# A change to a kernel

A Trainium2 kernel in Tile. Each change is traced through the code before it is run; then its result is given, and at the end why.

## The inputs

From the reference program:

~~~python
D_MODEL = 4096
BATCH = 1
SEQ = 256
DEPTH = 1
N_META = 16
ATTN_HEADS = 16
HEAD_DIM = 128
D_ATTN = ATTN_HEADS * HEAD_DIM
D_CONV = D_MODEL - D_ATTN
CONV_GROUPS = 16
CONV_WIDTH = 3
D_MIX = D_ATTN + D_CONV
D_IN = 4 * D_ATTN + 4 * D_CONV
Q_BLOCK = 128
EPS = 1e-6
kernel_name = "hymba_stickbreak_shortconv_hybrid"
_drawn_inputs = setup_inputs
def setup_inputs(seed: int = 0) -> dict:
    key = jax.random.key(seed)
    ks = jax.random.split(key, 10)
    f32 = jnp.float32
    x = jax.random.normal(ks[0], (BATCH, SEQ, D_MODEL), f32)
    meta_tokens = jax.random.normal(ks[1], (N_META, D_MODEL), f32)
    norm_g = 1.0 + 0.01 * jax.random.normal(ks[2], (DEPTH, D_MODEL), f32)
    w_in = jax.random.normal(ks[3], (DEPTH, D_MODEL, D_IN), f32) * (D_MODEL ** -0.5)
    conv_w = jax.random.normal(ks[4], (DEPTH, CONV_WIDTH, D_CONV), f32) * (CONV_WIDTH ** -0.5)
    attn_norm_g = 1.0 + 0.01 * jax.random.normal(ks[5], (DEPTH, D_ATTN), f32)
    conv_norm_g = 1.0 + 0.01 * jax.random.normal(ks[6], (DEPTH, D_CONV), f32)
    w_out = jax.random.normal(ks[7], (DEPTH, D_MIX, D_MODEL), f32) * (D_MIX ** -0.5)
    final_norm_g = 1.0 + 0.01 * jax.random.normal(ks[8], (D_MODEL,), f32)
    return {"x": x, "meta_tokens": meta_tokens, "norm_g": norm_g, "w_in": w_in,
            "conv_w": conv_w, "attn_norm_g": attn_norm_g, "conv_norm_g": conv_norm_g,
            "w_out": w_out, "final_norm_g": final_norm_g}
def setup_inputs(seed=0):
    import zlib
    import numpy as np
    out = dict(_drawn_inputs(seed))
    spreads = {}
    factors = {'norm_g': 4.176, 'attn_norm_g': 8.0, 'conv_norm_g': 8.0, 'final_norm_g': 5.659}
    for name, (base, spread) in spreads.items():
        noise = np.random.default_rng([zlib.crc32(name.encode()), seed]).standard_normal(out[name].shape)
        drawn = base * np.exp(spread * noise) if base else spread * noise
        out[name] = __import__('jax').numpy.asarray(drawn.astype(out[name].dtype))
    for name, factor in factors.items():
        out[name] = (out[name] * factor).astype(out[name].dtype)
    return out
~~~

## The kernel

This version passes the check below. Parts that the changes do not touch are left out, as marked.

~~~python
import math
from contextlib import ExitStack
import concourse.bass as bass
import concourse.tile as tile
from concourse import mybir
from concourse._compat import with_exitstack
F32 = mybir.dt.float32
F32R = mybir.dt.float32r
I32 = mybir.dt.int32
AF = mybir.ActivationFunctionType
ALU = mybir.AluOpType
AX = mybir.AxisListType
P = 128
D = 4096
KC = D // P
# ... lines 16 to 22 stand in the diff
GROUPS = 8
EPS = 1e-6
ZW = 416
NEG = -1.0e30
SEED = float(0x5F1FFFF9)
NA = 2.38924456
# ... lines 29 to 35 stand in the diff
    nc = tc.nc
    const = ctx.enter_context(tc.tile_pool(name="const", bufs=1))
    wk = ctx.enter_context(tc.tile_pool(name="wk", bufs=1))
    wp = ctx.enter_context(tc.tile_pool(name="wp", bufs=4))
    wp.tile([P, 48], F32, name="pad_w", bufs=1)
# ... lines 41 to 49 stand in the diff
    nc.vector.memset(ones, 1.0 / P)
    warm = bank("warm")
    for _ in range(WARM):
        nc.tensor.matmul(out=warm[:, :P], lhsT=ones, rhs=ones, start=True, stop=True)
    pt = const.tile([P, NPAR], F32, name="pt")
    nc.sync.dma_start(out=pt, in_=par)
# ... lines 56 to 105 stand in the diff
            where[i] = w2[c2]
            c2 += 1
    mixd = [dp.tile([P, 4, SEQ], F32, name=f"mixd{g}") for g in range(GROUPS - 1)]
    ident = const.tile([P, P], F32, name="ident")
    nc.vector.memset(ident, 0.0)
    nc.gpsimd.affine_select(out=ident, in_=ident, pattern=[[-1, P]], compare_op=ALU.not_equal, fill=1.0,
                            base=0, channel_multiplier=1)
    eight = const.tile([P, META], F32, name="eight")
    nc.vector.memset(eight, 1.0)
    nc.gpsimd.affine_select(out=eight, in_=eight, pattern=[[-8, META]], compare_op=ALU.is_ge, fill=0.0,
                            base=0, channel_multiplier=1)
    nc.gpsimd.affine_select(out=eight, in_=eight, pattern=[[8, META]], compare_op=ALU.is_ge, fill=0.0,
# ... lines 118 to 120 left out
    a3 = const.tile([META, P], F32, name="a3")
    nc.vector.memset(a3, 0.0)
    zmask = const.tile([P, L], F32, name="zmask")
    nc.vector.memset(zmask, 0.0)
    nc.gpsimd.affine_select(out=zmask[:, L - P:], in_=zmask[:, L - P:], pattern=[[-1, P]],
# ... lines 126 to 130 left out
    rstd = const.tile([P, L], F32, name="rstd")
# ... lines 132 to 136 left out
    def rsqrt_raw(src, n, eps, x, y, t):
        v = nc.vector
        v.tensor_scalar(out=x, in0=src, scalar1=eps, scalar2=None, op0=ALU.add)
        v.tensor_scalar(out=y.bitcast(I32), in0=x.bitcast(I32), scalar1=-0.5, scalar2=SEED,
                        op0=ALU.mult, op1=ALU.add)
        v.tensor_tensor(out=t, in0=y, in1=y, op=ALU.mult)
        v.tensor_tensor(out=t, in0=t, in1=x, op=ALU.mult)
        v.scalar_tensor_tensor(out=y, in0=t, scalar=-NA, in1=y, op0=ALU.add, op1=ALU.mult)
        v.scalar_tensor_tensor(out=t, in0=y, scalar=NB * NB, in1=y, op0=ALU.mult, op1=ALU.mult)
        v.tensor_tensor(out=t, in0=t, in1=x, op=ALU.mult)
        v.scalar_tensor_tensor(out=t, in0=t, scalar=-10.0 / 3.0, in1=t, op0=ALU.add, op1=ALU.mult)
        v.scalar_tensor_tensor(out=y, in0=t, scalar=5.0, in1=y, op0=ALU.add, op1=ALU.mult)
        return y
    def small(nm):
        return [wk.tile([P, 4], F32, tag=f"sm{i}", name=f"{nm}{i}") for i in range(3)]
    xctx = ExitStack()
    xp = xctx.enter_context(tc.tile_pool(name="xp", bufs=1, side="right"))
    xs = [xp.tile([P, 4, 2, XROW], F32R, name=f"xs{j}") for j in range(8)]
# ... lines 155 to 161 stand in the diff
        for i in range(parts):
            c = slice(2 * i // parts, 2 * (i + 1) // parts)
            nc.sync.dma_start(out=t[:, c, :], in_=xt[:, 2 * j + c.start:2 * j + c.stop, :])
        xr[j] = t
    def prep_x(j, parts=1):
        t = xr.pop(j)
        x = xs[j // 2][:, 2 * (j % 2):2 * (j % 2) + 2, :, :L]
        for i in range(2):
            g = pt[:, G0 + 2 * j + i:G0 + 2 * j + i + 1]
            if i or parts == 2:
                nc.vector.tensor_scalar(out=t[:, i, :], in0=t[:, i, :], scalar1=g, scalar2=None, op0=ALU.mult)
            else:
                nc.scalar.mul(out=t[:, i, :], in_=t[:, i, :], mul=g)
            if parts == 2:
                nc.scalar.copy(out=x[:, i, 0, :], in_=t[:, i, :])
                nc.vector.tensor_tensor(out=x[:, i, 1, :], in0=t[:, i, :], in1=x[:, i, 0, :].bitcast(F32), op=ALU.subtract)
# ... lines 178 to 183 stand in the diff
        v = nc.gpsimd
        v.tensor_tensor(out=f[:, 0, :], in0=a21, in1=a22, op=ALU.add)
# ... lines 186 to 208 stand in the diff
            if p[1] < 8:
                r, c = divmod(p[1], 4)
                nc.sync.dma_start(out=t, in_=xin[r * P:(r + 1) * P, c * 1024:(c + 1) * 1024])
            else:
                nc.sync.dma_start(out=t[:, :512], in_=xm)
        elif p[0] == "m":
            nc.sync.dma_start(out=t.rearrange("p (a b) -> p a b", a=4), in_=mixd[p[1]])
        elif i < 2:
            for h in range(2):
                nc.sync.dma_start(out=t[:, 512 * h:512 * h + 512], in_=where[i][:, 512 * h:512 * h + 512])
                if i == 0 and h == 0:
                    nc.sync.dma_start(out=xr[0][:, 1:, :], in_=xt[:, 1:2, :])
# ... lines 221 to 241 stand in the diff
            nc.scalar.activation(out=t[:, :w], in_=t[:, :w], func=AF.Square, accum_out=sq9[:, p[1]:p[1] + 1])
            return
        if p[0] == "m":
            t = raws.pop(i).rearrange("p (a b) -> p a b", a=4)
            h, lo = mixh[p[1]], mixl[p[1]]
# ... lines 247 to 276 stand in the diff
        s = 0 if b < 2 else META - 2
        o = ps[:, s:L]
# ... lines 279 to 324 stand in the diff
    def run_tasks(i):
        ready = [t for t in tasks if t[0] <= i]
        for t in ready:
            tasks.remove(t)
        for t in sorted(ready, key=lambda t: t[0]):
            t[1](*t[2])
    V, A, G, T = nc.vector, nc.scalar, nc.gpsimd, nc.tensor
    def finish_stats():
        sst = wk.tile([P, 4], F32, tag="sm3", name="sst")
        V.tensor_reduce(out=sst[:, 0:1], in_=sq9[:, 0:4], axis=AX.X, op=ALU.add)
        V.tensor_reduce(out=sst[:, 1:2], in_=sq9[:, 4:8], axis=AX.X, op=ALU.add)
        V.tensor_copy(out=sst[:, 2:3], in_=sq9[:, 8:9])
        rep = wk.tile([P, 3, P], F32, tag="u2", name="rep", bufs=2)
        for i in range(3):
            V.tensor_scalar(out=rep[:, i, :], in0=ones, scalar1=sst[:, i:i + 1], scalar2=None, op0=ALU.mult)
        ss = bank("ss_x")
        T.matmul(out=ss[:, :META], lhsT=rep[:, 2, :], rhs=eight, start=True, stop=True)
        T.matmul(out=ss[:, META:META + P], lhsT=rep[:, 0, :], rhs=ident, start=True, stop=True)
        T.matmul(out=ss[:, META + P:L], lhsT=rep[:, 1, :], rhs=ident, start=True, stop=True)
        m = wk.tile([P, L], F32, tag="zm", name="xmean")
        V.tensor_scalar(out=m, in0=ss[:, :L], scalar1=1.0 / 32.0, scalar2=None, op0=ALU.mult)
        x, y, t = (wk.tile([P, L], F32, tag=q, name=f"st{q}", bufs=2 if q == "u2" else 1) for q in ("u2", "zl", "kT1"))
        u = rsqrt_raw(m, L, EPS, x, y, t)
        V.tensor_scalar(out=rstd, in0=u, scalar1=RS, scalar2=None, op0=ALU.mult)
        V.tensor_scalar(out=sst[:, :2], in0=sst[:, :2], scalar1=1.0 / D, scalar2=None, op0=ALU.mult)
        u = rsqrt_raw(sst[:, :2], 2, EPS, *(q[:, :2] for q in small("rt")))
        V.tensor_scalar(out=rt, in0=u, scalar1=RS, scalar2=None, op0=ALU.mult)
        V.tensor_scalar(out=rq, in0=rt, scalar1=1.0 / math.sqrt(P), scalar2=None, op0=ALU.mult)
        V.tensor_tensor(out=rt2, in0=rt, in1=rt, op=ALU.mult)
# ... lines 354 to 356 left out
    def blocks(dst, src, n):
        d = dst.rearrange("p (c x) -> p c x", c=n)
        s = src.rearrange("p (c x) -> p c x", c=n)
        for i in range(4):
            for j in range(4):
                o = d[32 * j:32 * j + 32, :, 32 * i:32 * i + 32]
                x = s[32 * i:32 * i + 32, :, 32 * j:32 * j + 32]
                if (i + j) % 2:
# ... lines 365 to 378 stand in the diff
            y = wk.tile([P, 416], F32, tag="zs", name=f"yv{u}")
            V.transpose(out=y[:, :L + META], in_=vt[:, :L + META])
            vv = wk.tile([P, 2 * P], F32, tag=f"vv{u % 2}", name=f"vv{u}")
            blocks(vv, y[:, :2 * P], 2)
            v3 = wk.tile([META, P], F32, tag=f"v3{u % 2}", name=f"v3{u}")
# ... lines 384 to 462 stand in the diff
    def silu(g, q):
        z = gr[g][q][1]
        s = wk.tile([P, 2, 2, P], F32, tag="u2", name=f"sg{q}{g}", bufs=2)
        for t in range(2):
            A.activation(out=s[:, t], in_=z[:, t], func=AF.Sigmoid, scale=rt[:, t:t + 1])
            G.tensor_tensor(out=z[:, t], in0=z[:, t], in1=s[:, t], op=ALU.mult)
    def conv_out(g):
        bb, z = gr[g]["c"]
# ... lines 471 to 475 left out
    def norm(g, q):
        y = gr[g][q][1]
        f = 0 if q == "h" else 4
        ss = wk.tile([P, 4], F32, tag="sm3", name=f"ss{q}{g}")
        j = wk.tile([P, P], F32, tag="junk", name=f"j{q}{g}")
        for t in range(2):
            for u in range(2):
                A.activation(out=j, in_=y[:, t, u], func=AF.Square, scale=(rt if q == "h" else rt2)[:, t:t + 1],
                             accum_out=ss[:, 2 * u + t:2 * u + t + 1])
        V.tensor_scalar(out=ss, in0=ss, scalar1=1.0 / P, scalar2=None, op0=ALU.mult)
        r = rsqrt_raw(ss, 4, EPS, *small(f"n{q}{g}_"))
        V.tensor_tensor(out=ss, in0=r, in1=fac[:, f:f + 4], op=ALU.mult)
        for t in range(2):
            for u in range(2):
                A.mul(out=y[:, t, u], in_=y[:, t, u], mul=ss[:, 2 * u + t:2 * u + t + 1])
    def mix_t(g, q, u, o):
        y = gr[g][q][1]
        for t in range(2):
            T.transpose(out=o[:, t * P:(t + 1) * P], in_=y[:, t, u], identity=ident)
    def mix_out(g, q, us, o):
        m0 = 0 if q == "h" else 2
        gc = AG0 if q == "h" else CG0
        for i, u in enumerate(us):
            p = o[:, i * SEQ:(i + 1) * SEQ]
            gn = pt[:, gc + 2 * g + u:gc + 2 * g + u + 1]
            if g < GROUPS - 1:
                m = wk.tile([P, SEQ], F32, tag="u2", name=f"mf{q}{g}_{u}", bufs=2)
                A.mul(out=m, in_=p, mul=gn)
                A.dma_start(out=mixd[g][:, m0 + u, :], in_=m)
            else:
# ... lines 506 to 523 stand in the diff
        V.scalar_tensor_tensor(out=zm[:, :144], in0=z[:, :144], scalar=rq[:, 0:1], in1=zmask[:, P:],
                               op0=ALU.mult, op1=ALU.add)
        V.scalar_tensor_tensor(out=zm[:, 144:], in0=z[:, 144:ZW], scalar=rq[:, 1:2], in1=zmask,
                               op0=ALU.mult, op1=ALU.add)
        l = wk.tile([P, 448], F32, tag="zl", name=f"zl{g}_{u}")[:, :ZW]
        A.activation(out=l, in_=zm, func=AF.Abs)
        A.activation(out=l, in_=l, func=AF.Tanh, scale=0.5)
        A.activation(out=l, in_=l, func=AF.Ln, scale=0.5, bias=half)
        gr[g]["z", u] = zm, l
    def weights(g, u):
        zm, l = gr[g].pop(("z", u))
        s = wk.tile([P, 416], F32, tag="zs", name=f"zs{g}_{u}")
        V.scalar_tensor_tensor(out=s, in0=zm, scalar=0.0, in1=l, op0=ALU.max, op1=ALU.subtract)
        for c, n in ((0, 144), (144, L)):
            V.tensor_tensor_scan(out=l[:, c:c + n][:, ::-1], data0=one.broadcast_to([P, n]),
                                 data1=s[:, c:c + n][:, ::-1], initial=0.0, op0=ALU.mult, op1=ALU.add)
        V.tensor_tensor(out=s, in0=zm, in1=l, op=ALU.subtract)
        za = wk.tile([P, 448], F32, tag="zm", name=f"za{g}_{u}")
        G.memset(za[:, 3 * P:], 0.0)
        a = za[:, P:3 * P].rearrange("p (a b) -> p a b", a=2)
        A.activation(out=a, in_=s[:, :288].rearrange("p (a b) -> p a b", a=2)[:, :, :P], func=AF.Exp)
        A.activation(out=za[:, :P], in_=s[:, 272:400], func=AF.Exp)
        A.activation(out=za[:, 3 * P:3 * P + META], in_=s[:, P:P + META], func=AF.Exp)
        A.activation(out=za[:, 3 * P + 32:3 * P + 32 + META], in_=s[:, 400:], func=AF.Exp)
        gr[g]["za", u] = za
    def trans(g, u):
        za = gr[g].pop(("za", u))
        y = wk.tile([P, 448], F32, tag="zl", name=f"ya{g}_{u}")
        V.transpose(out=y, in_=za)
        blocks(at[:, P:], y[:, :3 * P], 3)
        V.tensor_copy(out=at[:META, P - META:P], in_=y[96:96 + META, 400:416])
        V.tensor_copy(out=a3[:, P - META:], in_=y[96:96 + META, 432:448])
    def po_mm(g, u, o):
        vv, v3 = hd[2 * g + u, "v"]
        T.matmul(out=o[:, :P], lhsT=at[:, 2 * P:3 * P], rhs=vv[:, :P], start=True, stop=False)
        T.matmul(out=o[:, :P], lhsT=at[:, :P], rhs=vv[:, P:], start=False, stop=True)
        T.matmul(out=o[:, P:SEQ], lhsT=at[:, 3 * P:], rhs=vv[:, :P], start=True, stop=False)
        T.matmul(out=o[:, P:SEQ], lhsT=at[:, P:2 * P], rhs=vv[:, P:], start=False, stop=False)
        T.matmul(out=o[:, P:SEQ], lhsT=a3, rhs=v3, start=False, stop=True)
# ... lines 563 to 617 stand in the diff
    def load_res(nb):
        c, w = cols(nb)
        for t in range(2):
            nc.sync.dma_start(out=res[t][:, c:c + w], in_=xin[t * P:(t + 1) * P, c:c + w])
        f = fgs["pool"].tile([P, 512], F32, tag="fg", name=f"fg{nb}", bufs=2)
        nc.sync.dma_start(out=f[:, :w], in_=fg[:, c:c + w].broadcast_to([P, w]))
        fgs[nb] = f
    def mm_out(i, ts):
        _, nb, kc = pieces[i]
        wh, wl = splits[i]
        _, w = cols(nb)
# ... lines 629 to 635 stand in the diff
                h = wh[:, kk * w:(kk + 1) * w]
                lo = wl[:, kk * w:(kk + 1) * w]
                o = psum["o", nb, t][:, :w]
                mh = mixh[m // 4][:, m % 4, t * P:(t + 1) * P]
                ml = mixl[m // 4][:, m % 4, t * P:(t + 1) * P]
                T.matmul(out=o, lhsT=ml, rhs=h, start=m == 0, stop=False)
                T.matmul(out=o, lhsT=mh, rhs=h, start=False, stop=False)
                T.matmul(out=o, lhsT=mh, rhs=lo, start=False, stop=m == UNITS - 1)
    def out_block(nb, t):
        c, w = cols(nb)
# ... lines 646 to 652 stand in the diff
            V.tensor_tensor(out=acc[t], in0=acc[t], in1=sqs[t], op=ALU.add)
        if nb == 7:
            V.tensor_scalar(out=acc[t], in0=acc[t], scalar1=1.0 / D, scalar2=EPS, op0=ALU.mult, op1=ALU.add)
    def finish(t):
        x, xb, y, ys, u = (const.tile([P, 1], F32, name=f"fin{t}_{i}") for i in range(5))
        v = nc.vector
        v.scalar_tensor_tensor(out=x, in0=sqs[t], scalar=1.0 / D, in1=acc[t], op0=ALU.mult, op1=ALU.add)
        v.tensor_scalar(out=y.bitcast(I32), in0=x.bitcast(I32), scalar1=-0.5, scalar2=SEED,
                        op0=ALU.mult, op1=ALU.add)
        v.tensor_scalar(out=xb, in0=x, scalar1=NB * NB, scalar2=None, op0=ALU.mult)
        v.tensor_scalar(out=u, in0=y, scalar1=y, scalar2=x, op0=ALU.mult, op1=ALU.mult)
        v.tensor_scalar(out=y, in0=u, scalar1=-NA, scalar2=y, op0=ALU.add, op1=ALU.mult)
        v.tensor_scalar(out=u, in0=y, scalar1=y, scalar2=xb, op0=ALU.mult, op1=ALU.mult)
        v.tensor_scalar(out=ys, in0=y, scalar1=RS, scalar2=None, op0=ALU.mult)
        v.tensor_scalar(out=u, in0=u, scalar1=-10.0 / 3.0, scalar2=u, op0=ALU.add, op1=ALU.mult)
        v.tensor_scalar(out=u, in0=u, scalar1=5.0, scalar2=ys, op0=ALU.add, op1=ALU.mult)
        c = 0
        for w, eng in ((256, v), (512, nc.scalar), (1024, v), (1024, nc.scalar), (1280, v)):
            r = res[t][:, c:c + w]
            if eng is v:
                v.tensor_scalar(out=r, in0=r, scalar1=u, scalar2=None, op0=ALU.mult)
            else:
                nc.scalar.mul(out=r, in_=r, mul=u)
            nc.sync.dma_start(out=out[t * P:(t + 1) * P, c:c + w], in_=r)
            c += w
    load_x0 = wk.tile([P, 2, L], F32, tag="cq", name="xr0")
    nc.sync.dma_start(out=load_x0[:, :1, :], in_=xt[:, :1, :])
    xr[0] = load_x0
# ... lines 681 to 691 stand in the diff
            load(loaded)
            loaded += 1
        while halved < min(i + SPLITS + ahead + 1, n):
            split(halved)
            halved += 1
        if i < 0:
            continue
# ... lines 699 to 712 stand in the diff
            _, nb, kc = p
            final = nb == 8
            mm_out(i, (0,) if final else (0, 1))
            if kc == 3:
                load_res(nb)
            if kc == (15 if nb < 7 else 7):
                for t in (0,) if final else (0, 1):
                    out_block(nb, t)
        run_tasks(i)
    assert not tasks
    finish(0)
    for i in range(n - 8, n):
        mm_out(i, (1,))
    out_block(8, 1)
    finish(1)
def _w1(w_in, np):
    w = w_in.reshape(KC, P, 8, HEADS, P).transpose(2, 3, 1, 0, 4)
# ... lines 730 to 760 stand in the diff
    import concourse.bacc as bacc
    from concourse.bass_utils import run_bass_kernel_spmd
    x = np.ascontiguousarray(np.asarray(inputs["x"])[0])
    meta = np.asarray(inputs["meta_tokens"])
    w_in = np.asarray(inputs["w_in"])[0]
    w_out = np.asarray(inputs["w_out"])[0]
    xt = np.concatenate([meta, x], axis=0).T.reshape(KC, P, L).transpose(1, 0, 2)
    w1 = _w1(w_in, np)
    w = w_out.reshape(2, GROUPS, 2, P, D).transpose(1, 0, 2, 3, 4).reshape(UNITS, P, D)
    wide = w[:, :, :3584].reshape(16, 2, P, 7, 512).transpose(3, 0, 2, 1, 4).reshape(112, P, 1024)
    thin = w[:, :, 3584:].reshape(8, 4, P, 2, 256).transpose(3, 0, 2, 1, 4).reshape(16, P, 1024)
    w2 = np.concatenate([wide, thin], axis=0)
    par = np.concatenate([
        np.asarray(inputs["norm_g"])[0].reshape(KC, P).T,
        np.asarray(inputs["conv_w"])[0].reshape(3, HEADS, P).transpose(2, 1, 0).reshape(P, 48),
        np.asarray(inputs["attn_norm_g"])[0].reshape(HEADS, P).T,
        np.asarray(inputs["conv_norm_g"])[0].reshape(HEADS, P).T,
    ], axis=1)
    arrays = {
        "xt": np.ascontiguousarray(xt),
        "xin": x,
        "xm": np.ascontiguousarray(meta.reshape(P, 512)),
        "par": np.ascontiguousarray(par),
        "fg": np.ascontiguousarray(np.asarray(inputs["final_norm_g"]).reshape(1, D)),
# ... lines 785 to 788 left out
    args = [nc.dram_tensor(n, a.shape, mybir.dt.from_np(a.dtype), kind="ExternalInput").ap()
            for n, a in arrays.items()]
    o = nc.dram_tensor("out", (SEQ, D), F32, kind="ExternalOutput").ap()
# ... lines 792 to 794 left out
    return r.results[0]["out"].reshape(1, SEQ, D)
~~~

## The check

Each version is built for the chip and then run in the instruction-level simulator with its race detector on. The run must end, and the outputs must be finite and agree with the reference within bounds. A version can fail by a data race, a semaphore race, a deadlock, NaN or inf, wrong values, a read of memory that it has not written, or a refusal by the build. The simulator fills memory that was never written with NaN and refuses most reads of bytes that still belong to an earlier tile. Tile gives a tile its slot at its first write; tiles of one tag take their slots in the order in which the code first writes them, while other ready work may be reordered; a deadlock over slots is found when the kernel is built.

## Change 1, to the kernel above

~~~diff
--- before.py
+++ after.py
@@ -16,7 +16,7 @@
 SEQ = 256
 META = 16
 L = SEQ + META
-XROW = 272
+XROW = 320
 HEADS = 16
 UNITS = 32
 UNITS_PER = 16
@@ -29,7 +29,8 @@
 NB = 0.703952253
 RS = -0.375 * NB
 WARM = 10
-LOADS, SPLITS = 4, 3
+LOADS, SPLITS, RING = 8, 5, 6
+SJ = (4, 6, 8, 10, 12, 14)
 G0, CW0, AG0, CG0, NPAR = 0, 32, 80, 96, 112
 @with_exitstack
 def kernel_body(ctx, tc, xt, xin, xm, par, fg, w1, w2, out):
@@ -41,9 +42,10 @@
     pp = ctx.enter_context(tc.tile_pool(name="pp", bufs=1, space=bass.MemoryType.PSUM))
     dp = ctx.enter_context(tc.tile_pool(name="dp", bufs=1, space=bass.MemoryType.DRAM))
     turn = [0]
-    def bank(nm, i=7):
+    hd = {}
+    def bank(nm, i=None):
         if i is None:
-            i = turn[0] % 8
+            i = turn[0] % 8 if "w_out" in hd else 4 + turn[0] % 4
             turn[0] += 1
         return pp.tile([P, 512], F32, tag=f"b{i}", name=nm)
     ones = wk.tile([P, P], F32, tag="zl", name="ones")
@@ -56,50 +58,29 @@
     pieces = []
     ends = {}
     fin = {}
-    for j in range(KC // 2):
-        pieces.append(("s", j))
+    ms = [("m", g) for g in range(GROUPS - 1)]
     for g in range(GROUPS):
-        if g == 0:
-            plan = [((1, b), (1, 1, 1, 1)) for b in (2, 3, 0, 1)]
-        elif g < GROUPS - 1:
-            plan = [((2 * g + (i // 2) % 2 if i < 4 else 2 * g + (i - 4) // 2, (2, 3, 2, 3, 0, 1, 0, 1)[i]), (2, 2))
-                    for i in range(8)]
-        else:
-            plan = [((2 * g + (i // 2) % 2 if i < 4 else 2 * g + (i - 4) // 2, (2, 3, 2, 3, 0, 1, 1)[i]),
-                     (1, 1, 2) if i in (1, 3) else (2, 2)) for i in range(7)]
-        counts = []
-        for blk, ns in plan:
-            done = 0
-            for n in ns:
-                counts.append([(blk, done + r) for r in range(n)])
-                done += n
-        for j, ps in enumerate(counts):
-            pieces.append(("A", g, j))
-            pieces.append(("B", g, j))
-            for blk, kc in ps:
-                pieces.append(("p", blk, kc))
-                if kc == 3:
-                    ends.setdefault(g, []).append(len(pieces) - 1)
-            pieces.append(("T", g, j))
-            pieces.append(("U", g, j))
-            if g == 0 and j < 7:
-                for q in {2: (2, 3), 4: (5, 6)}.get(j, (j + (j > 2) + (j > 4),)):
-                    pieces.append(("x", q))
+        for j in range(KC // 2):
+            pieces += [(q, g, j) for q in ("ABTU" if g and j in SJ else "AB")]
+            if g == 0 and 4 <= j < 13:
+                pieces.append(("x", j - 4))
         fin[g] = len(pieces) - 1
-    last = ("p", (UNITS_PER - 1, 0))
-    ms = [("m", g) for g in range(GROUPS - 1)]
-    pieces += [last + (0,), last + (1,), last + (2,), ms[0], last + (3,), ms[1]]
-    ends[GROUPS - 1].append(len(pieces) - 2)
+        for u, b in ((0, 0), (0, 1), (1, 0), (1, 1), (0, 2), (0, 3), (1, 2), (1, 3)):
+            for kc in range(4):
+                pieces.append(("p", (2 * g + u, b), kc))
+            ends.setdefault(g, []).append(len(pieces) - 1)
+            if g == GROUPS - 1 and b == 2 + u:
+                pieces += ms[2 * u:2 * u + 2]
     n1 = len(pieces)
     for nb in range(9):
         for kc in range(16 if nb < 7 else 8):
             pieces.append(("o", nb, kc))
-            if nb == 0 and kc % 2 == 0 and 2 + kc // 2 < GROUPS - 1:
-                pieces.append(ms[2 + kc // 2])
+            if nb == 0 and kc in (5, 6, 8):
+                pieces.append(ms[4 + (kc - 4) // 2])
     n = len(pieces)
     where, c1, c2 = {}, 0, 0
     for i, p in enumerate(pieces):
-        if p[0] in "spAB":
+        if p[0] in "pAB":
             where[i] = w1[c1]
             c1 += 1
         elif p[0] == "o":
@@ -155,7 +136,7 @@
     xp.tile([P, 40], F32, name="pad_x")
     sctx = ExitStack()
     sp = sctx.enter_context(tc.tile_pool(name="sp", bufs=1))
-    S = [sp.tile([P, 2, 4, P], F32R, name=f"sum{j}") for j in range(16)]
+    S = {j: sp.tile([P, 2, 4, P], F32R, name=f"sum{j}") for j in SJ}
     xr = {}
     def load_x(j, parts=1):
         t = wk.tile([P, 2, L], F32, tag="cb" if j % 2 else "cq", name=f"xr{j}")
@@ -178,6 +159,8 @@
         if parts == 1:
             nc.scalar.copy(out=x[:, :, 0, :], in_=t)
             nc.vector.tensor_tensor(out=x[:, :, 1, :], in0=t, in1=x[:, :, 0, :].bitcast(F32), op=ALU.subtract)
+        if j not in SJ:
+            return
         a11, a21 = t[:, 0, META:META + P], t[:, 0, META + P:]
         a12, a22 = t[:, 1, META:META + P], t[:, 1, META + P:]
         f = wk.tile([P, 4, P], F32, tag="u2", name=f"sf{j}", bufs=2)
@@ -186,23 +169,22 @@
         v.tensor_tensor(out=f[:, 2, :], in0=a11, in1=a21, op=ALU.subtract)
         v.tensor_tensor(out=f[:, 1, :], in0=f[:, 0, :], in1=a11, op=ALU.subtract)
         v.tensor_tensor(out=f[:, 3, :], in0=a12, in1=f[:, 1, :], op=ALU.subtract)
-        return f
-    def prep_s(j, f):
         nc.scalar.copy(out=S[j][:, 0], in_=f)
         nc.vector.tensor_tensor(out=S[j][:, 1], in0=f, in1=S[j][:, 0].bitcast(F32), op=ALU.subtract)
     mixh, mixl = [], []
-    def open_mix():
-        sctx.close()
-        mixp = ctx.enter_context(tc.tile_pool(name="mixp", bufs=1))
-        mixh.extend(mixp.tile([P, 4, SEQ], F32R, name=f"mixh{g}") for g in range(GROUPS))
-        mixl.extend(mixp.tile([P, 4, SEQ], F32R, name=f"mixl{g}") for g in range(GROUPS))
+    def open_mix(g0):
+        if g0 == 0:
+            sctx.close()
+        mixp = ctx.enter_context(tc.tile_pool(name=f"mixp{g0}", bufs=1))
+        mixh.extend(mixp.tile([P, 4, SEQ], F32R, name=f"mixh{g}") for g in range(g0, g0 + 4))
+        mixl.extend(mixp.tile([P, 4, SEQ], F32R, name=f"mixl{g}") for g in range(g0, g0 + 4))
     raws, splits, keep = {}, {}, {}
     def load(i):
         p = pieces[i]
         if p[0] in "TU":
             return
-        if p[0] == "s" and p[1] > 0:
-            load_x(p[1])
+        if p[:2] == ("A", 0) and p[2] > 0:
+            load_x(p[2])
         t = wp.tile([P, 1024], F32, tag="raw", name=f"raw{i}", bufs=5)
         raws[i] = t
         if p[0] == "x":
@@ -221,21 +203,11 @@
         else:
             nc.sync.dma_start(out=t, in_=where[i])
     sums = {}
-    def sum_t(g, j, a, b):
-        t = wp.tile([P, 1024], F32, tag="tt", name=f"t{g}_{j}", bufs=2)
-        nc.gpsimd.tensor_tensor(out=t[:, :512], in0=a[:, :512], in1=b[:, 512:], op=ALU.subtract)
-        nc.gpsimd.tensor_tensor(out=t[:, 512:], in0=a[:, 512:], in1=b[:, 512:], op=ALU.subtract)
-        return t
-    def sum_u(g, j, a, b, t):
-        u = wp.tile([P, 1024], F32, tag="tt", name=f"u{g}_{j}", bufs=2)
-        nc.gpsimd.tensor_tensor(out=u[:, 512:], in0=a[:, 512:], in1=t[:, :512], op=ALU.add)
-        nc.gpsimd.tensor_tensor(out=u[:, :512], in0=u[:, 512:], in1=b[:, :512], op=ALU.subtract)
-        return u
     def split(i):
         p = pieces[i]
-        if p[0] == "s":
-            f = prep_x(p[1], 2 if p[1] == 0 else 1)
-        w, parts = 1024, 2 if i < 2 else 1
+        if p[:2] == ("A", 0):
+            prep_x(p[2], 2 if p[2] == 0 else 1)
+        parts = 2 if i < 2 else 1
         if p[0] == "x":
             t = raws.pop(i)
             w = 1024 if p[1] < 8 else 512
@@ -247,30 +219,30 @@
             nc.scalar.copy(out=h, in_=t)
             nc.vector.tensor_tensor(out=lo, in0=t, in1=h.bitcast(F32), op=ALU.subtract)
             return
-        if p[0] in "TU":
-            t = sums.pop(p)
-        else:
-            t = raws.pop(i)
-        if p[0] == "B":
-            a = sums.pop(("A",) + p[1:])
-            tt = sum_t(p[1], p[2], a, t)
-            sums[("T",) + p[1:]] = tt
-            sums[("U",) + p[1:]] = sum_u(p[1], p[2], a, t, tt)
-            w = 512
-        elif p[0] == "A":
-            sums[p] = t
+        t = sums.pop(p) if p[0] in "TU" else raws.pop(i)
+        two = p[0] in "AB" and p[1] and p[2] in SJ
+        w = 512 if two and p[0] == "B" else 1024
         if i in keep:
             h, lo = keep[i]
         else:
-            h = wp.tile([P, 1024], F32R, tag="wh", name=f"wh{i}", bufs=4)
-            lo = wp.tile([P, 1024], F32R, tag="wl", name=f"wl{i}", bufs=4)
+            h = wp.tile([P, 1024], F32R, tag="wh", name=f"wh{i}", bufs=RING)
+            lo = wp.tile([P, 1024], F32R, tag="wl", name=f"wl{i}", bufs=RING)
         for q in range(parts):
             c = slice(q * w // parts, (q + 1) * w // parts)
             nc.scalar.copy(out=h[:, c], in_=t[:, c])
             nc.vector.tensor_tensor(out=lo[:, c], in0=t[:, c], in1=h[:, c].bitcast(F32), op=ALU.subtract)
         splits[i] = (h, lo)
-        if p[0] == "s":
-            prep_s(p[1], f)
+        if two and p[0] == "A":
+            sums[p] = t
+        elif two:
+            a = sums.pop(("A",) + p[1:])
+            s = wp.tile([P, 1024], F32, tag="tt", name=f"t{i}", bufs=1)
+            for q in range(2):
+                c = slice(512 * q, 512 * q + 512)
+                nc.vector.tensor_tensor(out=s[:, c], in0=a[:, c], in1=t[:, 512:], op=ALU.subtract)
+            nc.vector.tensor_tensor(out=a[:, 512:], in0=a[:, 512:], in1=s[:, :512], op=ALU.add)
+            nc.vector.tensor_tensor(out=a[:, :512], in0=t[:, :512], in1=a[:, 512:], op=ALU.subtract)
+            sums[("T",) + p[1:]], sums[("U",) + p[1:]] = s, a
     psum = {}
     def mm_k(ps, b, k, h, lo):
         x = xs[k // 4][:, k % 4, :, :L]
@@ -279,46 +251,51 @@
         nc.tensor.matmul(out=o, lhsT=h, rhs=x[:, 0, s:], start=k == 0, stop=False)
         nc.tensor.matmul(out=o, lhsT=h, rhs=x[:, 1, s:], start=False, stop=False)
         nc.tensor.matmul(out=o, lhsT=lo, rhs=x[:, 0, s:], start=False, stop=k == KC - 1)
-    def mm_p(i, j, a, h, lo):
-        first, final = pieces[i][2] == 0, pieces[i][2] == 15
-        o = psum["P", j]
-        nc.tensor.matmul(out=o, lhsT=a[1], rhs=h, start=first, stop=False)
+    def mm_p(key, j, a, h, lo):
+        o = psum[key]
+        last = left[key] == 1
+        nc.tensor.matmul(out=o, lhsT=a[1], rhs=h, start=key not in begun, stop=False)
+        begun.add(key)
         nc.tensor.matmul(out=o, lhsT=a[0], rhs=h, start=False, stop=False)
-        nc.tensor.matmul(out=o, lhsT=a[0], rhs=lo, start=False, stop=final)
+        nc.tensor.matmul(out=o, lhsT=a[0], rhs=lo, start=False, stop=last)
+        left[key] -= 1
+    begun, left = set(), {}
+    D11, D12, D21, D22, P1, P5, P7, P6 = range(8)
+    def works(i):
+        _, g, j = pieces[i]
+        lo_, hi_ = slice(0, 512), slice(512, 1024)
+        def a(t, kk):
+            k = 2 * j + kk
+            return [xs[k // 4][:, k % 4, q, META + t * P:META + (t + 1) * P] for q in range(2)]
+        if g == 0 or j not in SJ:
+            return {"A": ((D11, a(0, 0), lo_), (D21, a(1, 0), lo_), (D12, a(0, 1), hi_), (D22, a(1, 1), hi_)),
+                    "B": ((D11, a(0, 1), lo_), (D21, a(1, 1), lo_), (D12, a(0, 0), hi_), (D22, a(1, 0), hi_))}
+        def s(q):
+            return [S[j][:, 0, q - 1], S[j][:, 1, q - 1]]
+        return {"A": ((P1, a(0, 0), lo_), (D12, s(4), hi_)), "B": ((D11, a(0, 1), lo_),),
+                "T": ((P5, s(1), lo_), (P7, s(3), hi_)), "U": ((D21, a(1, 1), lo_), (P6, s(2), hi_))}
+    for i, p in enumerate(pieces):
+        if p[0] in "ABTU":
+            for q, _, _ in works(i)[p[0]]:
+                left[p[1], q] = left.get((p[1], q), 0) + 1
     def mm_in(i):
         p = pieces[i]
         if p[0] in "xm":
             return
         wh, wl = splits.pop(i)
-        if p[0] == "s":
-            if p[1] == 0:
-                for b in range(4):
-                    psum[0, b] = bank(f"s{b}", 3 + b)
-            for kk in range(8):
-                c = slice(kk * P, (kk + 1) * P)
-                mm_k(psum[0, kk % 4], kk % 4, 2 * p[1] + kk // 4, wh[:, c], wl[:, c])
-            return
         if p[0] == "p":
             _, (u, b), kc = p
             if kc == 0:
-                psum[u, b] = bank(f"mm{u}_{b}", None if (u, b) == (UNITS_PER - 1, 0) else 7)
+                psum[u, b, "p"] = bank(f"mm{u}_{b}")
             for kk in range(8):
                 c = slice(kk * P, (kk + 1) * P)
-                mm_k(psum[u, b], b, kc * 8 + kk, wh[:, c], wl[:, c])
+                mm_k(psum[u, b, "p"], b, kc * 8 + kk, wh[:, c], wl[:, c])
             return
-        _, g, j = p
-        lo_, hi_ = slice(0, 512), slice(512, 1024)
-        def a(t, kk):
-            k = 2 * j + kk
-            return [xs[k // 4][:, k % 4, q, META + t * P:META + (t + 1) * P] for q in range(2)]
-        def s(q):
-            return [S[j][:, 0, q - 1], S[j][:, 1, q - 1]]
-        work = {"A": ((1, a(0, 0), lo_), (3, s(4), hi_)), "B": ((2, a(0, 1), lo_),),
-                "T": ((5, s(1), lo_), (7, s(3), hi_)), "U": ((4, a(1, 1), lo_), (6, s(2), hi_))}[p[0]]
-        for q, st, c in work:
-            if j == 0:
-                psum["P", q] = bank(f"P{q}_{g}", q - 1)
-            mm_p(i, q, st, wh[:, c], wl[:, c])
+        for q, st, c in works(i)[p[0]]:
+            key = p[1], q
+            if key not in begun:
+                psum[key] = bank(f"P{q}_{p[1]}", q)
+            mm_p(key, p[2], st, wh[:, c], wl[:, c])
     tasks = []
     def later(at, fn, *args):
         tasks.append((at, fn, args))
@@ -365,14 +342,13 @@
                     V.tensor_copy(out=o, in_=x)
                 else:
                     A.copy(out=o, in_=x)
-    hd = {}
     cy = {}
     def k_block(u, src):
         kt = wk.tile([P, L], F32, tag=f"kT{u % 2}", name=f"kT{u}")
         V.tensor_tensor(out=kt, in0=src, in1=rstd, op=ALU.mult)
         hd[u, "k"] = kt
     def v_block(u, src, at_):
-        vt = wk.tile([P, 448], F32, tag="zm", name=f"vt{u}")
+        vt = wk.tile([P, L + META], F32, tag="vt", name=f"vt{u}")
         G.memset(vt[:, L:L + META], 0.0)
         V.tensor_tensor(out=vt[:, :L], in0=src, in1=rstd, op=ALU.mult)
         def vtrans():
@@ -384,79 +360,53 @@
             for i in range(4):
                 A.copy(out=v3[:, 32 * i:32 * i + 32], in_=y[32 * i:32 * i + META, 2 * P:2 * P + 32])
             hd[u, "v"] = (vv, v3)
-        if at_ is None:
-            vtrans()
-        else:
-            later(at_, vtrans)
+        later(at_, vtrans)
     def c_block(u, src):
-        c = wk.tile([P, 416], F32, tag="zs", name=f"cc{u}")[:, :SEQ + 2]
-        if u > 1:
-            V.tensor_tensor(out=c, in0=src, in1=rstd[:, META - 2:], op=ALU.mult)
-        else:
-            A.copy(out=c, in_=src)
+        c = wk.tile([P, SEQ + 2], F32, tag="cc", name=f"cc{u}")
+        V.tensor_tensor(out=c, in0=src, in1=rstd[:, META - 2:], op=ALU.mult)
         hd[u, "c"] = c
     def h_block(u, src, at_):
         c = hd.pop((u, "c"))
         V.tensor_tensor(out=c, in0=src, in1=c, op=ALU.mult)
         def conv():
-            for _ in range(1 if u > 1 else 2):
-                V.tensor_tensor(out=c, in0=c, in1=rstd[:, META - 2:], op=ALU.mult)
+            V.tensor_tensor(out=c, in0=c, in1=rstd[:, META - 2:], op=ALU.mult)
             y = wk.tile([P, SEQ], F32, tag=f"cy{u % 2}", name=f"cy{u}")
             w = [pt[:, CW0 + 3 * u + i:CW0 + 3 * u + i + 1] for i in range(3)]
             V.tensor_scalar(out=y, in0=c[:, 0:SEQ], scalar1=w[0], scalar2=None, op0=ALU.mult)
             V.scalar_tensor_tensor(out=y, in0=c[:, 1:SEQ + 1], scalar=w[1], in1=y, op0=ALU.mult, op1=ALU.add)
             V.scalar_tensor_tensor(out=y, in0=c[:, 2:SEQ + 2], scalar=w[2], in1=y, op0=ALU.mult, op1=ALU.add)
             cy[u] = y
-        if at_ is None:
-            hd[u, "conv"] = conv
-        else:
-            later(at_, conv)
+        later(at_, conv)
     def plain_block(u, b, e):
-        ps = psum.pop((u, b))
+        ps = psum.pop((u, b, "p"))
         if b == 0:
             k_block(u, ps[:, :L])
         elif b == 1:
-            v_block(u, ps[:, :L], e + 4)
+            v_block(u, ps[:, :L], e + 4 if u % 2 == 0 else e + 2)
         elif b == 2:
             c_block(u, ps[:, META - 2:L])
         else:
-            h_block(u, ps[:, META - 2:L], e + (1 if u > 1 else 4))
-    first = {}
-    def keep_first():
-        for b, tag in ((0, "kT0"), (1, "cq"), (2, "cb")):
-            t = wk.tile([P, 1024 if b else L], F32, tag=tag, name=f"first{b}")
-            w = SEQ + 2 if b == 2 else L
-            A.copy(out=t[:, :w], in_=psum.pop((0, b))[:, L - w:L])
-            first[b] = t[:, :w]
-        hd[0, "c"] = first[2]
-        h_block(0, psum.pop((0, 3))[:, META - 2:L], None)
-    def scale_first():
-        kt = first[0]
-        V.tensor_tensor(out=kt, in0=kt, in1=rstd, op=ALU.mult)
-        hd[0, "k"] = kt
-        v_block(0, first[1], None)
-        hd[0, "conv"]()
+            h_block(u, ps[:, META - 2:L], e + 1)
     gr = {}
-    def evict_1(g):
+    def evict_sums(g):
         cq = wk.tile([P, 2, 512], F32, tag="cq", name=f"cq{g}")
         cb = wk.tile([P, 2, 512], F32, tag="cb", name=f"cb{g}")
-        u = wk.tile([P, 512], F32, tag="u2", name=f"u{g}", bufs=2)
-        A.copy(out=u, in_=psum["P", 1])
-        A.copy(out=cb[:, 0], in_=psum["P", 3])
-        V.tensor_tensor(out=cq[:, 0], in0=psum["P", 2], in1=u, op=ALU.add)
-        gr[g] = dict(cq=cq, cb=cb, u=u)
-    def evict_2(g):
+        gr[g] = dict(cq=cq, cb=cb)
+        if g == 0:
+            return
+        p1, p5, p7, p6 = (psum.pop((g, q)) for q in (P1, P5, P7, P6))
+        A.copy(out=cq[:, 0], in_=p1)
+        V.tensor_tensor(out=cb[:, 0], in0=p6, in1=cq[:, 0], op=ALU.add)
+        V.tensor_tensor(out=cq[:, 1], in0=p7, in1=cb[:, 0], op=ALU.add)
+        V.scalar_tensor_tensor(out=cb[:, 0], in0=p5, scalar=-1.0, in1=cb[:, 0], op0=ALU.mult, op1=ALU.add)
+        V.scalar_tensor_tensor(out=cb[:, 1], in0=p5, scalar=-1.0, in1=cq[:, 1], op0=ALU.mult, op1=ALU.add)
+    def evict(g):
         s = gr[g]
-        V.tensor_tensor(out=s["cq"][:, 1], in0=psum["P", 7], in1=s["u"], op=ALU.add)
-    def evict_3(g):
-        s = gr[g]
-        cq, cb, u = s["cq"], s["cb"], s.pop("u")
-        V.tensor_tensor(out=cq[:, 1], in0=psum["P", 6], in1=cq[:, 1], op=ALU.add)
-        V.tensor_tensor(out=u, in0=psum["P", 6], in1=u, op=ALU.add)
-        V.scalar_tensor_tensor(out=u, in0=psum["P", 5], scalar=-1.0, in1=u, op0=ALU.mult, op1=ALU.add)
-        V.tensor_tensor(out=cb[:, 0], in0=cb[:, 0], in1=u, op=ALU.add)
-        V.scalar_tensor_tensor(out=cb[:, 1], in0=psum["P", 5], scalar=-1.0, in1=cq[:, 1], op0=ALU.mult, op1=ALU.add)
-        V.scalar_tensor_tensor(out=cq[:, 1], in0=psum["P", 4], scalar=-1.0, in1=cq[:, 1], op0=ALU.mult, op1=ALU.add)
+        for q, d in ((D11, s["cq"][:, 0]), (D21, s["cq"][:, 1]), (D12, s["cb"][:, 0]), (D22, s["cb"][:, 1])):
+            if g:
+                V.tensor_tensor(out=d, in0=psum.pop((g, q)), in1=d, op=ALU.add)
+            else:
+                A.copy(out=d, in_=psum.pop((g, q)))
         for c, q in (("cq", "h"), ("cb", "c")):
             v = s[c].rearrange("p t (u w x) -> p t u w x", u=2, w=2)
             s[q] = v[:, :, :, 0, :], v[:, :, :, 1, :]
@@ -506,18 +456,18 @@
                 h, lo = mixh[g][:, m0 + u, :], mixl[g][:, m0 + u, :]
                 A.mul(out=h, in_=p, mul=gn)
                 V.scalar_tensor_tensor(out=lo, in0=p, scalar=gn, in1=h.bitcast(F32), op0=ALU.mult, op1=ALU.subtract)
-    def q_t(g, i=7):
+    def q_t(g):
         q = gr[g]["h"][0]
-        o = bank(f"qT{g}", i)
+        o = bank(f"qT{g}")
         for u in range(2):
             for t in range(2):
                 c = (2 * u + t) * P
                 T.transpose(out=o[:, c:c + P], in_=q[:, t, u], identity=ident)
         A.copy(out=q, in_=o.rearrange("p (u t x) -> p t u x", u=2, t=2))
-    def scores(g, u, i=7):
+    def scores(g, u):
         q = gr[g]["h"][0]
         kt = hd[2 * g + u, "k"]
-        z = bank(f"z{g}_{u}", i)
+        z = bank(f"z{g}_{u}")
         T.matmul(out=z[:, :144], lhsT=q[:, 0, u], rhs=kt[:, :144], start=True, stop=True)
         T.matmul(out=z[:, 144:ZW], lhsT=q[:, 1, u], rhs=kt, start=True, stop=True)
         zm = wk.tile([P, 448], F32, tag="zm", name=f"zm{g}_{u}")[:, :ZW]
@@ -563,55 +513,51 @@
     def po_out(g, u, o):
         gt = gr[g]["h"][1][:, :, u]
         V.tensor_tensor(out=gt, in0=o[:, :SEQ].rearrange("p (t x) -> p t x", t=2), in1=gt, op=ALU.mult)
-    def conv_t(us, i=7):
-        o = bank(f"ct{us[0]}", i)
+    def conv_t(us):
+        o = bank(f"ct{us[0]}")
         for n, u in enumerate(us):
             for t in range(2):
                 T.transpose(out=o[:, n * SEQ + t * P:n * SEQ + (t + 1) * P], in_=cy[u][:, t * P:(t + 1) * P], identity=ident)
         for n, u in enumerate(us):
             A.copy(out=cy[u], in_=o[:, n * SEQ:(n + 1) * SEQ])
-    def po_conv(g, u, i=7):
-        o = bank(f"po{g}_{u}", i)
+    def po(g, u):
+        o = bank(f"po{g}_{u}")
         po_mm(g, u, o)
-        mix_t(g, "c", u, o[:, SEQ:])
         po_out(g, u, o)
-        mix_out(g, "c", (u,), o[:, SEQ:])
-    def mix_heads(g, i=7):
-        o = bank(f"mx{g}", i)
+    def mix(g, q):
+        o = bank(f"mx{q}{g}")
         for u in range(2):
-            mix_t(g, "h", u, o[:, u * SEQ:(u + 1) * SEQ])
-        mix_out(g, "h", (0, 1), o)
+            mix_t(g, q, u, o[:, u * SEQ:(u + 1) * SEQ])
+        mix_out(g, q, (0, 1), o)
     def plan_group(g):
         f = fin[g]
-        if g < GROUPS - 1:
-            e = ends[g + 1]
-            i = 7
-            qt, z0, po0, z1, po1, mh = (e[q] + 2 for q in (0, 1, 2, 3, 5, 6))
-        else:
-            i = None
-            qt, z0, po0, z1, po1, mh = (f + q for q in (3, 4, 12, 11, 18, 23))
+        later(f + 1, silu, g, "h")
         later(f + 1, silu, g, "c")
-        later(f + 1, silu, g, "h")
-        later(f + 2, conv_out, g)
-        later(f + 5, norm, g, "c")
-        later(qt, q_t, g, i)
-        for u, z, po in ((0, z0, po0), (1, z1, po1)):
-            later(z, scores, g, u, i)
-            later(z + (5 if i else 3), weights, g, u)
-            later(z + (9 if i else 5), trans, g, u)
-            later(po, po_conv, g, u, i)
-        later(po1 + 2, norm, g, "h")
-        later(mh, mix_heads, g, i)
+        later(f + 2, q_t, g)
+        for u, z in ((0, f + 6), (1, f + 15)):
+            later(z, scores, g, u)
+            later(z + 3, weights, g, u)
+            later(z + 5, trans, g, u)
+            later(z + 8, po, g, u)
+        later(f + 25, norm, g, "h")
+        later(f + 29 if g < GROUPS - 1 else n1 + 1, mix, g, "h")
+        e = ends[g][7]
+        later(e + 2, conv_t, (2 * g, 2 * g + 1))
+        later(e + 3, conv_out, g)
+        later(e + 5, norm, g, "c")
+        later(e + 8, mix, g, "c")
     res, fgs, acc, sqs = [], {}, [], []
     def open_tail():
+        hd["w_out"] = True
         xctx.close()
+        open_mix(4)
         tp = ctx.enter_context(tc.tile_pool(name="tp", bufs=1, side="right"))
         res.extend(tp.tile([P, D], F32, name=f"res{t}") for t in range(2))
         acc.extend(tp.tile([P, 1], F32, name=f"acc{t}") for t in range(2))
         sqs.extend(tp.tile([P, 1], F32, name=f"sq{t}") for t in range(2))
         fgs["pool"] = tp
         tp.tile([P, 24], F32, name="pad_k")
-        for ci in range(n - 8, n - 4):
+        for ci in range(n - 8, n - RING):
             keep[ci] = (tp.tile([P, 1024], F32R, name=f"kh{ci}"), tp.tile([P, 1024], F32R, name=f"kl{ci}"))
     def cols(nb):
         return (nb * 512, 512) if nb < 7 else (3584 + (nb - 7) * 256, 256)
@@ -629,7 +575,7 @@
         nm = 1024 // w
         if kc == 0:
             for t in ts:
-                psum["o", nb, t] = bank(f"mo{nb}_{t}", None)
+                psum["o", nb, t] = bank(f"mo{nb}_{t}")
         for t in ts:
             for kk in range(nm):
                 m = nm * kc + kk
@@ -646,7 +592,7 @@
         r = res[t][:, c:c + w]
         y = wk.tile([P, 512], F32, tag="u2", name=f"y{nb}_{t}", bufs=2)[:, :w]
         V.tensor_tensor(out=y, in0=psum.pop(("o", nb, t))[:, :w], in1=r, op=ALU.add)
-        j = bank(f"junk{nb}_{t}", None)
+        j = bank(f"junk{nb}_{t}")
         A.activation(out=j[:, :w], in_=y, func=AF.Square, accum_out=sqs[t] if nb else acc[t])
         V.tensor_tensor(out=r, in0=y, in1=fgs[nb][:, :w], op=ALU.mult)
         if 0 < nb < 8:
@@ -681,11 +627,8 @@
     loaded, halved = 0, 0
     for g in range(GROUPS):
         plan_group(g)
-    later(ends[0][1] + 2, finish_stats)
-    later(ends[0][1] + 5, scale_first)
-    later(ends[0][3] + 2, conv_t, (0, 1))
-    for g in range(1, GROUPS):
-        later(ends[g][4] + 2, conv_t, (2 * g, 2 * g + 1))
+    tasks.sort(key=lambda t: t[0])
+    later(fin[0] + 1, finish_stats)
     for i in range(1 - SPLITS, n):
         ahead = min(4, max(0, i - (n - 16) + 5))
         while loaded < min(i + LOADS + ahead + 1, n):
@@ -699,14 +642,14 @@
         p = pieces[i]
         if i < n1:
             mm_in(i)
-            if p[0] == "s" and p[1] == 15:
-                keep_first()
             if p[0] == "p" and p[2] == 3:
                 plain_block(*p[1], i)
-            if p[0] in "BTU" and p[2] == 15:
-                {"B": evict_1, "T": evict_2, "U": evict_3}[p[0]](p[1])
-                if p[:2] == ("U", GROUPS - 1):
-                    open_mix()
+            if p[0] == ("U" if p[1] else "B") and p[2] == SJ[-1]:
+                evict_sums(p[1])
+                if p[1] == GROUPS - 1:
+                    open_mix(0)
+            if i in fin.values():
+                evict(pieces[i][1])
         elif p[0] == "o":
             if not res:
                 open_tail()
@@ -730,31 +673,17 @@
     q, k, v, g, b, c, h, z = w
     kinds = (k, v, c, h)
     out = []
-    for j in range(KC // 2):
-        out.append(np.concatenate([kinds[i][0][:, kk] for kk in (2 * j, 2 * j + 1) for i in range(4)], axis=1))
     for gr in range(GROUPS):
-        u0, u1 = 2 * gr, 2 * gr + 1
-        n1 = (q[u0], g[u0], q[u1], g[u1])
-        n2 = (b[u0], z[u0], b[u1], z[u1])
-        if gr == 0:
-            order = [(2, 1), (3, 1), (0, 1), (1, 1)]
-            ns = [1] * 16
-        else:
-            order = [(2, u0), (3, u0), (2, u1), (3, u1), (0, u0), (1, u0), (0, u1), (1, u1)]
-            if gr == GROUPS - 1:
-                order[6:] = order[7], order[6]
-            ns = [2] * 16 if gr < GROUPS - 1 else [2, 2, 1, 1, 2, 2, 2, 1, 1, 2, 2, 2, 2, 2, 2, 2]
-        ps = [(blk, kc) for blk in order for kc in range(4)]
+        us = 2 * gr, 2 * gr + 1
+        n1 = [t[u] for u in us for t in (q, g)]
+        n2 = [t[u] for u in us for t in (b, z)]
         for j in range(KC // 2):
             k1, k2 = 2 * j, 2 * j + 1
             out.append(np.concatenate([t[:, k1] for t in n1] + [t[:, k2] for t in n2], axis=1))
             out.append(np.concatenate([t[:, k2] for t in n1] + [t[:, k1] for t in n2], axis=1))
-            for _ in range(ns[j]):
-                (kind, u), kc = ps.pop(0)
-                out.append(kinds[kind][u][:, 8 * kc:8 * kc + 8].reshape(P, 1024))
-        while ps:
-            (kind, u), kc = ps.pop(0)
-            out.append(kinds[kind][u][:, 8 * kc:8 * kc + 8].reshape(P, 1024))
+        for u, kind in ((0, 0), (0, 1), (1, 0), (1, 1), (0, 2), (0, 3), (1, 2), (1, 3)):
+            for kc in range(4):
+                out.append(kinds[kind][us[u]][:, 8 * kc:8 * kc + 8].reshape(P, 1024))
     return np.ascontiguousarray(np.stack(out))
 def kernel(**inputs):
     import numpy as np
~~~

### Trace

1. Hunks in order.
   - XROW 272→320, so the `xs` tiles grow.
   - LOADS, SPLITS, RING = 8, 5, 6, and SJ names six j values.
   - `hd` moves up. `bank` gives b4..b7 until `"w_out"` is in `hd`.
   - `pieces` is rebuilt: AB(TU) per j, then 32 "p" pieces. `ends`, `fin` and the "m" places change.
   - `S` becomes a dict of 6. `prep_x` returns early outside SJ. `open_mix(g0)` opens one pool per call and is called twice.
   - `load`/`split`: the "s" kind goes, rings wh and wl have 6 slots, tt has 1, and raw A is reused in place.
   - `mm_p`/`works`/`mm_in`: keys are (g, q), banks b0..b7.
   - v, c and h blocks get tags vt and cc; the first-block special cases go.
   - Evictions become `evict_sums`/`evict`. The q_t, scores, po, mix and conv_t banks rotate.
   - `plan_group` has new offsets. `open_tail` keeps 2 pairs.
   - The task list is sorted, then `finish_stats` is added.
   - `_w1` is repacked.

2. Space, as changes per partition. `xs` is 8·4·2·320·4 = 81920, was 69632: +12288. `S` is 24576, was 65536: −40960. wh/wl gain 2·2·4096 = +16384. tt loses 4096. vt and cc add about 2.3 KiB. The first phase shrinks by about 14 KB. After `open_mix(0)`, 32768 replaces 24576, still below the passing peak. In the tail `xs` is gone, the mix tiles total 65536 as before, and keep falls from 32768 to 16384, which covers the larger rings. No space refusal is seen.

3. Do weights match pieces? `where` consumes `w1` for "pAB": per j A then B, then four kc for (0,0),(0,1),(1,0),(1,1),(0,2),(0,3),(1,2),(1,3). `_w1` appends in that order. "x" takes no w1 entry. Matches.

4. Can raw's 5 slots stick? At i=-4 loads reach piece 4: five raws, before any split. With A0 B1 T2 U3 A4 B5 A6 B7, the sixth raw is B7. Load 7 is written after splits through 3, and U3 is the last reader of A0. A0's slot can be free by then. The all-SJ case has more room. Closed.

5. Do wh/wl stick? In the steady state splits i..i+5 are live, six slots. At the end `mm_out(i, (1,))` re-reads n-8..n-1: six in the ring, and `range(n - 8, n - RING)` keeps n-8 and n-7. That is eight. During `ahead`, a split may wait for an earlier mm, which does not depend on that split. No cycle.

6. Do the PSUM banks collide? D sums use b0..b3, and P1, P5, P7, P6 use b4..b7 from j=4 of each later group, which is piece 8 of the group. The previous group's last rotating bank is `later(e + 8, mix, g, "c")`, with e its last piece, so e+8 is piece 7. That is before piece 8. P sums are popped in `evict_sums` at U of j=14, before any "p". Group 0 has no P sums. Closed.

7. Slots of wk. `cc`: `c_block` at f+20, conv at f+25, next `c_block` at f+28. `zs`: weights at f+9, vtrans at f+12, weights at f+18 in the same iteration as the second vtrans, whose temporary is consumed inside its function. `zm`/`zl`: each scores, weights, trans chain ends (f+11) before the next scores (f+15). cq/cb: the `xr` tiles are consumed by `prep_x` well before `evict(0)` writes. Closed.

8. Data for attention. k of head 0 at f+4, scores at f+6. v at f+8 plus 4 = f+12, po at f+14. Second head: k f+12, scores f+15, v f+16+2, po f+23. Good. For mix: `open_mix(4)` runs at n1, and the piece m4 sits at n1+6 and is split at n1+1. `mix(7, "h")` is at n1+1, after the opening. Good.

9. Statistics: who writes `rt` before the first read? The writer is `V.tensor_scalar(out=rt, in0=u, scalar1=RS, ...)` in `finish_stats`. The first reader is `A.activation(out=s[:, t], in_=z[:, t], func=AF.Sigmoid, scale=rt[:, t:t + 1])` in `silu`. In the old version `finish_stats` was at `ends[0][1] + 2` and `silu` at `fin[0] + 1`. The old `ends[0]` came from blocks interleaved one per j: the second block's fourth kc fell at j=7, far before fin[0]. Now both are at fin[0]+1.

10. Which of the two runs first? `plan_group(0)` appends `later(f + 1, silu, g, "h")` and `later(f + 1, silu, g, "c")`. Then `tasks.sort(key=lambda t: t[0])`, and only afterwards `later(fin[0] + 1, finish_stats)`, so it goes last in the list. `run_tasks(f+1)` builds `ready` in list order: silu h, silu c, finish_stats. Its `sorted(ready, key=lambda t: t[0])` is stable, and all three keys equal f+1. So the order traced is silu h, silu c, finish_stats. No task at a smaller index writes `rt`: the only tasks due by f+1 are these three.

11. Could dependency tracking reverse it? Dependencies follow the order in which the code issues accesses. The read of `rt` comes first and the write is a later write after read, so the activation cannot be made to wait for it. The simulated ScalarE therefore takes `scale` from bytes that no instruction has written. The tile declaration of `rt` is in left-out lines (132 to 136). If those lines cleared it, the scale would be a constant and group 0's gates would be wrong values instead. The printed lines show `finish_stats` as the only writer, and the fault stands either way.

12. Neighbours. `rq` is first read in `scores` at f+6 and `rstd` in `k_block` at f+4, both after `finish_stats`. `sq9` is filled by splits of the "x" pieces, all in j 4..12 of group 0, so before fin[0]. Only the two group 0 `silu` calls are early. Their operand is a legal [P, 1] scale, so nothing in the operand form refuses it.

13. Weighing. Space, rings, banks and weight order close. The fault in steps 9 to 11 is certain on every schedule, since it lies in the issue order: the first sigmoid of group 0 reads `rt` before `finish_stats` writes it. The forecast is a read of never-written memory at that activation. NaN reported later, or wrong gates had the tile been cleared, are the lesser alternatives.

Verdict before the run: it reads memory that it has not written, or goes out of bounds (chance of passing: 4 in 100).

### Result

The version read memory that it had not written, or went out of bounds.

~~~text
RuntimeError: Attempt to read data for sbuf tensor rt_115 (id: 16) accessed memory that's uninitialized
~~~

## Trying a fix

Steps 9 to 11 found this fault. The message's `rt_115` (id 16) is the `rt` tile that group 0's `silu` reads as `scale` before `finish_stats` writes it. A repair must put `finish_stats` first among the tasks keyed `fin[0] + 1`.

~~~diff
--- before.py
+++ after.py
@@ -626,8 +626,8 @@
     xr[0] = load_x0
     loaded, halved = 0, 0
+    later(fin[0] + 1, finish_stats)
     for g in range(GROUPS):
         plan_group(g)
     tasks.sort(key=lambda t: t[0])
-    later(fin[0] + 1, finish_stats)
     for i in range(1 - SPLITS, n):
         ahead = min(4, max(0, i - (n - 16) + 5))
~~~

Both sorts are stable, so `finish_stats` now runs before the two `silu` tasks of equal key, and `rt` is written before its first read. All nine columns of `sq9` are filled by then, and `ones` is read before `stzl` takes its slot. No tile or bank is added. The build had already ended before the message. The remaining risk is a wrong value or a race further on, which the early stop hid. Chance of passing: 84 in 100.

The patched version passed the check.

The run confirms that `rt` is written before its first read, and that the outputs, which the early stop had hidden, agree with the reference; the patched version was not run on a chip. The patch cures the fault and keeps the whole change. The cause's "must put `finish_stats` first among the tasks keyed `fin[0] + 1`" is too strong: by the code, a smaller key after the last "x" split would also serve.

## Why change 1 failed

Tile takes dependencies from the order in which the code issues accesses, so a write issued later waits for an earlier read, never the reverse. The printed list order and stable sorts decide the case. Before the change, the key `ends[0][1] + 2` lay about half way through group 0 and kept the two apart.

A chip would be harmed too: the Trainium skill, in "ScalarE: Activation LUTs", gives ACTIVATE as `func(scale * in + bias)`, so leftover SBUF bytes would scale the sigmoid and spoil group 0's gates.

The trace in hindsight. Step 10 decided it, with step 9 naming the writer and the reader. In step 2, "vt and cc add about 2.3 KiB" is too high: the tiles are 288·4 = 1152 and 258·4 = 1032 bytes, 2184 in all, about 2.1 KiB. The fall of about 14 KB still holds: 12288 − 40960 + 16384 − 4096 + 2184 = −14200. Step 11 left open whether a left-out line cleared `rt` at its declaration, and the first result settles that none did. The patched version passed with its tiles, rings, banks and weight order unchanged, so the forecasts of steps 2 to 8 that no refusal, deadlock or wrong value would come from them held in the check. The trace named no second fault, and the run showed none.

To carry over. When tasks are queued by index and a producer is moved to the same index as its consumers, follow append order and the stable sort to see which is issued first, because Tile builds its dependencies from that order.
